# A change to a kernel

A Trainium2 kernel in raw Bass. Each change is traced through the code before it is run; then its result is given, and at the end why.

## The inputs

From the reference program:

~~~python
D_MODEL = 1024
BATCH = 1
SEQ = 512
DEPTH = 1
DEC_BATCH = 8
DEC_SEQ = 4
PAST_LEN = 2048
PAGE_SIZE = 128
ATT_HEADS = 8
ATT_KV_HEADS = 2
ATT_HEAD_DIM = 64
ATT_GROUP = ATT_HEADS // ATT_KV_HEADS
WINDOW = 128
ROPE_THETA = 10000.0
DN_HEADS = 4
DN_HEAD_DIM = 128
CONV_WIDTH = 4
DN_CHUNK = 64
MEM_LEN = 256
X_HEADS = 4
X_HEAD_DIM = D_MODEL // X_HEADS
N_KEYS = 128
N_EXPERTS = N_KEYS * N_KEYS
PEER_HEADS = 8
PEER_QDIM = 256
PEER_TOPK = 16
PEER_BLOCK = 128
LN_EPS = 1e-5
RMS_EPS = 1e-6
NEG_INF = -1e30
DEEPNORM_ALPHA = (2 * DEPTH) ** 0.25
DEEPNORM_BETA = (8 * DEPTH) ** -0.25
ATT_Q = ATT_HEADS * ATT_HEAD_DIM
ATT_KV = ATT_KV_HEADS * ATT_HEAD_DIM
DN_W = DN_HEADS * DN_HEAD_DIM
MIX_WIDTH = ATT_Q + DN_W
CONV_CH = 3 * DN_W
IN_SIZES = (ATT_Q, ATT_KV, ATT_KV, CONV_CH, DN_HEADS, DN_HEADS, DN_W)
IN_SPLITS = tuple(int(s) for s in np.cumsum(IN_SIZES)[:-1])
kernel_name = 'hymba_swa_gdn_peer_step'
~~~

The reference program's inputs, by name, type and shape:

~~~text
x_prompt: float32 [1, 512, 1024]
x_sample: float32 [8, 4, 1024]
cache_swa_k: float32 [1, 8, 128, 2, 64]
cache_swa_v: float32 [1, 8, 128, 2, 64]
state_dn: float32 [1, 8, 4, 128, 128]
state_dn_conv: float32 [1, 8, 3, 1536]
cache_mem_k: float32 [1, 8, 256, 4, 256]
cache_mem_v: float32 [1, 8, 256, 4, 256]
mem_prompt: float32 [1, 256, 1024]
w_in: float32 [1, 1024, 2824]
w_conv: float32 [1, 4, 1536]
dn_a_log: float32 [1, 4]
dn_dt_bias: float32 [1, 4]
dn_norm_g: float32 [1, 128]
attn_sinks: float32 [1, 8]
w_o: float32 [1, 1024, 1024]
ln1_g: float32 [1, 1024]
ln1_b: float32 [1, 1024]
w_cq: float32 [1, 1024, 1024]
w_ck: float32 [1, 1024, 1024]
w_cv: float32 [1, 1024, 1024]
w_co: float32 [1, 1024, 1024]
ln2_g: float32 [1, 1024]
ln2_b: float32 [1, 1024]
w_pq: float32 [1, 1024, 8, 256]
peer_keys1: float32 [1, 128, 128]
peer_keys2: float32 [1, 128, 128]
peer_u: float32 [1, 16384, 1024]
peer_v: float32 [1, 16384, 1024]
ln3_g: float32 [1, 1024]
ln3_b: float32 [1, 1024]
~~~

## The kernel

This version passes the check below. Parts that the changes do not touch are left out, as marked.

~~~python
from contextlib import ExitStack
import concourse.bass as bass
from concourse import mybir
F32 = mybir.dt.float32
F32R = mybir.dt.float32r
U32 = mybir.dt.uint32
ALU = mybir.AluOpType
ACT = mybir.ActivationFunctionType
AX = mybir.AxisListType.X
P = 128
D = 1024
KD = D // P
SEQ = 512
NB, NL = 8, 4
SAMP = NB * NL
TOK = SEQ + SAMP
# ... lines 17 to 24 left out
NK = 128
# ... lines 26 to 57 left out
A_XT = A_X + NT * D
A_FREE = A_XT + KD * TOK
# ... lines 60 to 104 left out
def words(c, at, *shape, rows=P):
    n = 1
    for s in shape:
        n *= s
    start = max(x for x in c.tensors if x <= at)
    v = c.tensors[start][0:rows, at - start:at - start + n]
    return shaped(v, *shape)
# ... lines 112 to 118 left out
def over(ap, axis, shape):
    return ap.unsqueeze(axis).broadcast_to(shape)
# ... lines 121 to 124 left out
HI, LO = 0, 1
QUADS = P // SAMP
def plain(ap):
    return ap.bitcast(F32)
def rounded(c, name, at, *shape):
    n = 1
    for s in shape:
        n *= s
    base = c.nc.lookup_mloc(c.tensors[0]).addr
    return shaped(c.nc.alloc_sbuf_tensor_at(name, [P, n], F32R, offset=base + 4 * at, align_bytes=16)[:, :], *shape)
def passes3(pe, out, weights, moving, start=True, stop=True):
    last = len(weights) - 1
    for k, (w, m) in enumerate(zip(weights, moving)):
        pe.matmul(out, w[HI], m[HI], start=start and k == 0, stop=False)
        pe.matmul(out, w[HI], m[LO], start=False, stop=False)
        ins = pe.matmul(out, w[LO], m[HI], start=False, stop=stop and k == last)
# ... lines 141 to 147 left out
A_HA = A_FREE
# ... lines 149 to 156 left out
A_RING = A_PXL + KD * TOK
W_RING = 3
PIECE = 2 * P
SLOT = KD * (PIECE + 8)
# ... lines 161 to 189 left out
def phase_project(c):
    nc, d = c.nc, c.dram
    xa = words(c, A_X, NT, D)
    xh, xl = rounded(c, "projected_x_high", A_XT, KD, TOK), rounded(c, "projected_x_low", A_PXL, KD, TOK)
# ... lines 194 to 199 left out
    raw = [words(c, A_RING + SLOT * i, SLOT) for i in range(W_RING)]
    low = [rounded(c, f"w_in_low{i}", A_RING + SLOT * i, SLOT) for i in range(W_RING)]
    high = [rounded(c, f"w_in_high{i}", A_RING + SLOT * (W_RING + i), SLOT) for i in range(W_RING)]
# ... lines 203 to 208 left out
    first = {item[1]: g for g, item in reversed(list(enumerate(plan)))}
    second = {p: next(g for g, item in enumerate(plan) if item[1] == p and g > first[p]) for p in range(len(PIECES))}
# ... lines 211 to 222 left out
    with nc.Block(no_gpsimd_drain=True) as block:
        @block.sync
        def _(sp):
# ... lines 226 to 228 left out
            def load_piece(p):
                c0, w = PIECES[p]
                sp.dma_start(piece(raw, p), d.w_in[0].rearrange("(k p) c -> p k c", p=P)[:, :, c0:c0 + w]).then_inc(piece_in[p % W_RING], 16)
# ... lines 232 to 254 left out
        def _(pe):
            pe.wait_ge(ident_in, 16)
            for g, item in enumerate(plan):
                if XG <= g - 8:
                    pe.wait_ge(evacuated, g - 7)
                elif g >= 8:
                    pe.wait_ge(x_lo, g - 7)
                kind, p = item[0], item[1]
                if p is not None and first[p] == g:
# ... lines 264 to 272 left out
                elif kind == "state":
# ... lines 274 to 276 left out
                elif kind == "conv":
# ... lines 278 to 281 left out
                elif kind == "turn":
# ... lines 283 to 286 left out
                elif kind == "new":
# ... lines 288 to 296 left out
        def _(act):
# ... lines 298 to 300 left out
            def split(p):
# ... lines 302 to 304 left out
                act.copy(piece(high, p), piece(raw, p)).then_inc(w_hi, 1)
            for g, item in enumerate(plan):
# ... lines 307 to 315 left out
                elif kind == "state":
                    act.copy(cw[:], src[:, 0:CCH * 28].rearrange("p (c j) -> p c j", j=28)).then_inc(evacuated, 1)
                    split(1)
                elif kind == "conv":
# ... lines 320 to 328 left out
                elif kind == "turn":
# ... lines 330 to 333 left out
                elif kind == "new":
                    q = item[2]
                    act.copy(nco[:, 512 * q:512 * q + 512], src[0:27]).then_inc(evacuated, 1)
                else:
# ... lines 338 to 344 left out
                    elif at > C_B:
# ... lines 346 to 354 left out
        def _(v):
            step = c.dve_step.on(v)
            def split(p):
                v.wait_ge(w_hi, p + 1)
                v.tensor_tensor(piece(low, p), piece(raw, p), plain(piece(high, p)), ALU.subtract).then_inc(w_lo, 1)
            v.memset(hc[:, :, 0:3], 0.0)
            v.memset(hd[:, 4, :], 0.0).then_inc(pads, 1)
            for g in range(XG):
# ... lines 363 to 365 left out
                v.tensor_tensor(xl[:, 4 * h:4 * h + 4, cols], bank(c, g % 8, 4 * r).rearrange("p (k t) -> p k t", k=4),
                                plain(xh[:, 4 * h:4 * h + 4, cols]), ALU.subtract).then_inc(x_lo, 1)
# ... lines 368 to 425 left out
assert W_SW1 + 224 <= A_NEWC and A_ROW + 108 <= A_FREE
# ... lines 427 to 430 left out
def phase_window(c):
# ... lines 432 to 449 left out
    memh, meml = rounded(c, "mem_high", A_MEMT, KD, MEM), rounded(c, "mem_low", A_XT, KD, MEM)
    w_mem = [words(c, a, KD, XD) for a in W_RAW]
    w_meml = [rounded(c, f"mem_weight_low{i}", a, KD, XD) for i, a in enumerate(W_RAW)]
    w_memh = [rounded(c, f"mem_weight_high{i}", a, KD, XD) for i, a in enumerate(W_HIGH)]
# ... lines 454 to 471 left out
    with nc.Block(no_gpsimd_drain=True) as block:
# ... lines 473 to 713 left out
        def _(v):
            step = c.dve_step.on(v)
            def keep_q(n, o, no):
                v.wait_ge(turned, no)
                v.tensor_copy(qt[:, 0:4, tile_cols(n)], bank(c, o).rearrange("p (j t) -> p j t", j=4)).then_inc(q_out, 1)
            def low_memory(i):
                v.wait_ge(mem_hi, i + 1)
                part = slice(4 * (i % 2), 4 * (i % 2) + 4), slice(P * (i // 2), P * (i // 2) + P)
                v.tensor_tensor(meml[:, *part], bank(c, 6 + i % 2).rearrange("p (k t) -> p k t", k=4), plain(memh[:, *part]), ALU.subtract).then_inc(mem_lo, 1)
            def split(i):
                v.wait_ge(w_hi, i + 1)
                v.tensor_tensor(w_meml[i % M_RING], w_mem[i % M_RING], plain(w_memh[i % 2]), ALU.subtract).then_inc(w_lo, 1)
# ... lines 726 to 835 left out
def phase_delta(c):
# ... lines 837 to 890 left out
    with nc.Block(no_gpsimd_drain=True) as block:
# ... lines 892 to 901 left out
        def _(pe):
# ... lines 903 to 945 left out
            def first(i):
# ... lines 947 to 972 left out
            for i in range(len(items) + 1):
                if i < len(items):
                    first(i)
# ... lines 976 to 1273 left out
M_G = A_FREE
# ... lines 1275 to 1303 left out
def phase_cross(c):
# ... lines 1305 to 1307 left out
    xh, xl = rounded(c, "x_high", A_XT, KD, TOK), rounded(c, "x_low", M_XL, KD, TOK)
    w_o = [words(c, M_WO + 2 * D * i, 2, D) for i in range(4)]
    w_oh, w_ol = ([rounded(c, f"w_o_{x}{i}", a + 2 * D * i, 2, D) for i in range(4)] for x, a in (("high", M_WOH), ("low", M_WO)))
    w_cq = [words(c, a, KD, 2 * P) for a in CQ_RAW]
    w_cql = [rounded(c, f"w_cq_low{i}", a, KD, 2 * P) for i, a in enumerate(CQ_RAW)]
    w_cqh = [rounded(c, f"w_cq_high{i}", a, KD, 2 * P) for i, a in enumerate(CQ_HIGH)]
    mkt, mv, mk = words(c, M_MKT, KD, MEM), words(c, M_MV, 2, D), words(c, M_CQ3, 2, D)
    w_co, w_coh, w_col = [None] * KD, [None] * KD, [None] * KD
    for k0, at, n in X_CO_LOW:
        raw, low = words(c, at, n, D), rounded(c, f"w_co_low{k0}", at, n, D)
        for k in range(n):
            w_co[k0 + k], w_col[k0 + k] = raw[:, k], low[:, k]
    for k0, at, n in X_CO_HIGH:
        high = rounded(c, f"w_co_high{k0}", at, n, D)
        for k in range(n):
            w_coh[k0 + k] = high[:, k]
    q, ol = words(c, X_Q, KD, TOK), rounded(c, "o_low", X_OL, KD, TOK)
# ... lines 1325 to 1347 left out
    k_in, v_in = [s(f"mem_k_in{i}") for i in range(2)], [s(f"mem_v_in{b}") for b in range(NB)]
# ... lines 1349 to 1363 left out
    with nc.Block(no_gpsimd_drain=True) as block:
        @block.sync
        def _(sp):
# ... lines 1367 to 1382 left out
            def load_values(b):
                sp.dma_start(vs[b % 6], d.cache_mem_v[0, b].rearrange("(m p) h c -> p m (h c)", p=P)).then_inc(v_in[b], 16)
# ... lines 1385 to 1410 left out
        def _(pe):
# ... lines 1412 to 1562 left out
            for b in range(NB):
                pe.wait_ge(v_in[b], 16)
# ... lines 1565 to 1584 left out
        def _(act):
            def keep_turned(sem, no, at, h, n, o):
                r = ROWS[n]
                act.wait_ge(sem, no + 1)
# ... lines 1589 to 1694 left out
        def _(v):
            step = c.dve_step.on(v)
            def low_turned(no, h, n, o):
                r = ROWS[n]
                v.wait_ge(x_hi, no + 1)
                cols = tile_cols(n)
                v.tensor_tensor(xl[:, 4 * h:4 * h + 4, cols], bank(c, o, 4 * r).rearrange("p (k t) -> p k t", k=4), plain(xh[:, 4 * h:4 * h + 4, cols]),
                                ALU.subtract).then_inc(x_lo, 1)
            v.wait_ge(x_hi, 1)
            v.tensor_tensor(xl[:, 0:4, SEQ:TOK], sample_mix, plain(xh[:, 0:4, SEQ:TOK]), ALU.subtract).then_inc(x_lo, 1)
            for j, (n, h) in enumerate(MIX_TURNS):
                low_turned(j + 1, h, n, j % 8)
            for p in range(4):
                v.wait_ge(wo_hi, p + 1)
                v.tensor_tensor(w_ol[p], w_o[p], plain(w_oh[p]), ALU.subtract).then_inc(wo_lo, 1)
# ... lines 1710 to 1717 left out
            def split_cq(p):
                v.wait_ge(cq_hi, p + 1)
                v.tensor_tensor(w_cql[p], w_cq[p], plain(w_cqh[p]), ALU.subtract).then_inc(cq_lo, 1)
# ... lines 1721 to 1761 left out
            def split_co(k):
                v.wait_ge(co_hi, k + 1)
                v.tensor_tensor(w_col[k], w_co[k], plain(w_coh[k]), ALU.subtract).then_inc(co_lo, 1)
# ... lines 1765 to 1783 left out
            for g in range(KD):
                v.wait_ge(o_hi, g + 1)
                v.tensor_tensor(ol[:, g, 0:SEQ], bank(c, g % 4), plain(xh[:, g, 0:SEQ]), ALU.subtract).then_inc(o_lo, 1)
# ... lines 1787 to 1802 left out
            v.tensor_tensor(ol[:, :, SEQ:TOK], bank(c, 4, KD * SAMP).rearrange("p (c t) -> p c t", c=KD), plain(xh[:, :, SEQ:TOK]),
# ... lines 1804 to 1810 left out
F_SC = A_FREE
# ... lines 1812 to 1818 left out
def phase_scores(c):
# ... lines 1820 to 1830 left out
    PAIRS = 3
    with nc.Block(no_gpsimd_drain=True) as block:
# ... lines 1833 to 1842 left out
        def _(pe):
# ... lines 1844 to 1848 left out
            def queries(h):
                pe.wait_ge(w_lo, h + 1)
                for i in range(4):
# ... lines 1852 to 1856 left out
                    ins = passes3(pe, bank(c, i, HALF), [[wr[:, h % 2, x, k, NK * ch:NK * ch + NK] for x in (HI, LO)] for k in range(KD)],
                                  [[xr[:, x, k, cols] for x in (HI, LO)] for k in range(KD)])
# ... lines 1859 to 1903 left out
        def _(v):
            for k in range(KD):
                v.wait_ge(x_hi, k + 1)
                v.tensor_tensor(xr[:, LO, k], xt[:, k], plain(xr[:, HI, k]), ALU.subtract).then_inc(x_lo, 1)
            def split(h):
                v.wait_ge(w_hi, h + 1)
                v.tensor_tensor(wr[:, h % 2, LO], w[:, h % 4], plain(wr[:, h % 2, HI]), ALU.subtract).then_inc(w_lo, 1)
# ... lines 1911 to 1922 left out
TG = 32
GT = 3
DN = SEQ - P
OCT = 8
BF16 = mybir.dt.bfloat16
DENSE = DN // P
NTG = DN // TG
# ... lines 1930 to 1933 left out
BEFORE = NQ - QT * NTG - 1
EACH = QG // (QT * UG)
PAIRS = PH * TOPK
PAIRS_EACH = PAIRS // QUADS
ROWSETS = PAIRS_EACH + PAIRS
# ... lines 1939 to 1944 left out
H_B = H_V + 3 * 256
H_K = H_B + 6 * 128
H_X = H_K + NT * 3 * 128
# ... lines 1948 to 1950 left out
H_C = H_G + 2 * UG * DN
H_RX = H_C + PH * WIDE
P_IDS = A_FREE - 2 * ROWSETS
P_HID = P_IDS + ROWSETS
assert H_RX + D <= P_IDS
F_GST = (F_SC, F_SC + NK * TG)
SEARCHED = A_FREE + 2 * KD * TOK + NT * 16 * NK + 4 * D + 6 * 4 * P + TOK
OUTPUTS = A_FREE + 4 * 4 * D + 4 * 4 * TOK
V_FIRST = A_FREE + 2 * KD * TOK
GATES_FIRST = SEARCHED + H_V - F_SC_END
F_LAST = F_SC + 4 * 16 * NK
assert 2 * NK * TG <= F_LAST - F_SC and 2 * DN <= H_K - H_V and 4 * DN <= PH * 256
SLOTS = (F_LAST, F_LAST + D, H_R, H_R + D, H_RX)
RING = len(SLOTS)
def after(eng, sem, n):
    if not isinstance(n, int) or n > 0:
        eng.wait_ge(sem, n)
UNROLL = 2
def span(eng, first, stop, body):
    assert (stop - first) % UNROLL == 0
    with eng.Fori(first, stop - UNROLL + 1, UNROLL) as i:
        body(i, first % 2)
        for more in range(1, UNROLL):
            body(i + more, (first + more) % 2)
def looped(eng, first, stop, last, body):
    for i in range(first):
        body(i, i % 2)
    span(eng, first, stop, body)
    for i in range(stop, last):
        body(i, i % 2)
def loads(i, slot):
    return 16 * (i // 2 + 1) if isinstance(i, int) else (i - slot) * 8 + 16
GATES_AT = 25
DOT_EVERY, LOW_EVERY = 2.2, 4.7
DOTS_BY = {4: 0, GT: 16, 0: 32, 1: 46, 2: 59}
def phase_hidden(c):
    nc, d = c.nc, c.dram
    xr = shaped(c.xr[:, :], 2, KD, TOK)
    xa, sc = words(c, A_X, NT, D), words(c, F_SC, NT, 16, NK)
    u, hid = words(c, H_U, 2, UG, D), words(c, H_G, 2, UG, DN)
    utr = shaped(c.utr[:, :], 2, 2, KD, P)
    best, where, keys16 = words(c, H_V, 16, 16), words(c, H_V + 256, 256).bitcast(U32), words(c, H_V + 512, 128).bitcast(BF16)
    where = where.rearrange("p (g k) -> p g k", g=16)
    cand, hot16 = words(c, H_C, PH, WIDE), words(c, H_E, 2 * D).bitcast(BF16)
    row = [words(c, H_B + 128 * i, 128) for i in range(6)]
    top, pair, hi, lo, hif, lof = row[0], row[1].bitcast(U32), row[2].bitcast(U32), row[3].bitcast(U32), row[4], row[5]
    tail, second = row[2], row[3]
    places = words(c, H_B + 512, 2, PAIRS)
    kept, kt = words(c, H_K, NT, 3, 128), words(c, H_T, 4, DN)
    gate, inv = words(c, H_V, DN), words(c, H_V + DN, DN)
    firm = plain(c.hot[:, :])
    hot2, gated = [firm[:, 0:OCT * P], firm[:, 2 * OCT * P:3 * OCT * P]], [firm[:, OCT * P:2 * OCT * P], words(c, H_HOT, OCT * P)]
    gst = [words(c, a, NK, TG) for a in F_GST]
    ident, iota, one_head = cst(c, K_ID, P), cst(c, K_IOTA, NK), cst(c, K_HEAD, P)
    xs, ring = words(c, H_X, D), [words(c, a, D) for a in SLOTS]
    small = plain(c.gate_hi[:, :])
    eid, head_sum, gates_of = small[:, 0:PAIRS], small[:, PAIRS:PAIRS + PH], {4: small[:, 256:384], GT: small[:, 384:512]}
    ids, hid_s = words(c, P_IDS, ROWSETS).bitcast(U32), words(c, P_HID, ROWSETS)
    s = c.sem
# ... lines 2010 to 2016 stand in the diff
        ("first_v", V_FIRST, (4, D)), ("first_gates", GATES_FIRST, (NTG, 4, TG)), ("first_hidden", GATES_FIRST + 4 * DN, (4, DN)))]
    turned, ut_kept, ut_low, hid_done, gelu_done = (s("expert_" + x) for x in ("u_turned", "u_kept", "u_low_set", "hidden_done", "gelu_done"))
    picked, pairs_turned, pairs_out, exps, sums, gates_set = (s("peer_" + x) for x in (
        "tile_picked", "pairs_turned", "pairs_turned_out", "gate_exps", "gate_sums", "gates_set"))
    hot_set, hot_first, made, gkept = s("gated_one_hots_set"), s("first_one_hots_set"), s("gates_made"), s("gates_kept")
    xs_in, ids_set, exp_s, gelu_s = s("sample_x_in"), s("expert_ids_set"), s("gathered_gate_exps"), s("gathered_gelu")
    row_in, row_used, gated_s = [s(f"expert_row_in{i}") for i in range(RING)], s("expert_row_used"), s("gathered_gates_set")
    u_rows = d.peer_u[0].rearrange("(b a) d -> a b d", a=P)
    def token_groups(eng, group, tokens):
        def body(tg, slot):
            for i in range(QT):
                for b in range(UG):
                    group(tg * QT + (BEFORE + i), (BEFORE + i) % 2, b)
                    tokens(tg, slot, i * UG + b)
        looped(eng, 2, NTG - 2, NTG, body)
    with nc.Block(no_gpsimd_drain=True) as block:
        @block.sync
        def _(sp):
            def load(q, slot):
                after(sp, turned, q * UG - UG)
                sp.dma_start(u[:, slot], u_rows[:, bass.ds(q * UG, UG)]).then_inc(u_in[slot], 16)
            def group(q, slot, b):
                if b == 0:
                    if not isinstance(q, int) or q + 1 < NQ:
                        load(q + 1, 1 - slot)
                else:
                    if not isinstance(q, int) or q > 0:
                        store(q - 1, 1 - slot)
            def store(q, slot):
                sp.wait_ge(gelu_done, q * UG + UG)
                sp.dma_start(c.hidden_dram[:, bass.ds(q * UG, UG), 0:DN], hid[:, slot]).then_inc(hid_stored[slot], 16)
            def store_gates(tg, slot):
                sp.wait_ge(gkept, tg * QG + QG)
                sp.dma_start(c.gates_dram[:, bass.ds(tg, 1)].rearrange("p g k t -> p (g k) t"), gst[slot]).then_inc(gates_stored[slot], 16)
# ... lines 2051 to 2056 stand in the diff
            looped(sp, 3, BEFORE, BEFORE, lambda q, slot: [group(q, slot, b) for b in range(UG)])
# ... lines 2058 to 2074 stand in the diff
        @block.tensor
        def _(pe):
            def turn(n, slot, b):
                after(pe, ut_low, n - 1)
                for k in range(KD):
                    ins = pe.transpose(bank(c, 4 * b, D)[:, P * k:P * k + P], u[:, slot, b, P * k:P * k + P], ident)
                ins.then_inc(turned, 1)
            def hidden(n, b, between, afterwards):
                pe.wait_ge(ut_kept, n + 1)
                after(pe, gelu_done, n - 1)
                o = bank(c, 2 + b, DN)
                for k in range(KD):
                    pe.matmul(o, utr[:, b, HI, k], xr[:, HI, k, 0:DN], start=(k == 0), stop=False)
                    pe.matmul(o, utr[:, b, HI, k], xr[:, LO, k, 0:DN], start=False, stop=False)
                between()
                pe.wait_ge(ut_low, n + 1)
                for k in range(KD):
                    ins = pe.matmul(o, utr[:, b, LO, k], xr[:, HI, k, 0:DN], start=False, stop=(k == KD - 1))
                ins.then_inc(hid_done, 1)
                afterwards()
            def nothing():
                pass
            def group(q, slot, b, between=nothing, afterwards=nothing):
                n = q * UG + b
                if b == 0:
                    turn(n + 1, slot, 1)
                elif not isinstance(q, int) or q + 1 < NQ:
                    pe.wait_ge(u_in[1 - slot], loads(q + 1, 1 - slot))
                    turn(n + 1, 1 - slot, 0)
                hidden(n, b, between, afterwards)
            def tokens(tg, i):
                g = tg * QG + i
                slot, first = i // 2 % 2, i % 2 * 4
                if first == 0:
                    pe.wait_ge(hot_set, tg * (QG // 2) + (i // 2 + 1))
                after(pe, gkept, g - 1)
                for t in range(4):
                    cols = slice(P * (first + t), P * (first + t) + P)
                    ins = pe.matmul(bank(c, 6 + i % 2)[:, P * t:P * t + P], hot2[slot][:, cols], gated[slot][:, cols], start=True, stop=True)
                ins.then_inc(made, 1)
            def sums_of_gates():
                pe.wait_ge(exps, 1)
                pe.matmul(bank(c, 6, DN), one_head, gate, start=True, stop=True).then_inc(sums, 1)
# ... lines 2118 to 2129 left out
            def body(tg, slot):
                for i in range(QT):
                    for b in range(UG):
                        at = (i * UG + b) * EACH
                        group(tg * QT + (BEFORE + i), (BEFORE + i) % 2, b, lambda: tokens(tg, at), lambda: tokens(tg, at + 1))
            looped(pe, 2, NTG - 2, NTG, body)
# ... lines 2136 to 2138 left out
        def _(act):
            def keep(n, b):
                after(act, hid_done, n - 1)
                act.wait_ge(turned, n + 1)
                act.copy(utr[:, b, HI], bank(c, 4 * b, D).rearrange("p (k a) -> p k a", k=KD)).then_inc(ut_kept, 1)
            def group(q, slot, b):
                n = q * UG + b
                if b == 0 or not isinstance(q, int) or q + 1 < NQ:
                    keep(n + 1, 1 - b)
                if b == 0:
                    after(act, hid_stored[slot], loads(q, slot) - 16)
                act.wait_ge(hid_done, n + 1)
                act.activation(hid[:, slot, b], bank(c, 2 + b, DN), ACT.Gelu_apprx_tanh).then_inc(gelu_done, 1)
# ... lines 2152 to 2154 left out
            def tokens(tg, slot, j):
                if j == 0:
                    after(act, gates_stored[slot], loads(tg, slot) - 16)
                for i in range(EACH * j, EACH * j + EACH):
                    act.wait_ge(made, tg * QG + (i + 1))
                    act.copy(gst[slot][:, :, 4 * i:4 * i + 4].rearrange("p k t -> p t k"), bank(c, 6 + i % 2).rearrange("p (t k) -> p t k", t=4)).then_inc(gkept, 1)
# ... lines 2161 to 2164 left out
            for i, n in enumerate((4, GT)):
# ... lines 2166 to 2177 left out
            act.wait_ge(row_used, ROWSETS)
            act.activation(hid_s, hid_s, ACT.Gelu_apprx_tanh).then_inc(gelu_s, 1)
        @block.gpsimd
        def _(pool):
            pool.wait_ge(ids_set, 1)
            for no in range(ROWSETS):
                i = no % RING
                if no == PAIRS_EACH:
                    pool.wait_ge(ids_set, 2)
                after(pool, row_used, no - RING + 1)
                pool.indirect_dma_start(out=ring[i], out_offset=None, in_=d.peer_u[0],
                                        in_offset=bass.IndirectOffsetOnAxis(ap=ids[:, no:no + 1], axis=0)).then_inc(row_in[i], 16)
        @block.vector
        def _(v):
            step = c.dve_step.on(v)
            lows, dots, spent = [0], [0], [0.0, 0.0]
            def low():
                n = lows[0]
                v.wait_ge(ut_kept, n + 1)
                v.tensor_tensor(utr[:, n % 2, LO], bank(c, 4 * (n % 2), D).rearrange("p (k a) -> p k a", k=KD), plain(utr[:, n % 2, HI]),
                                ALU.subtract).then_inc(ut_low, 1)
                lows[0] += 1
            def dot():
                no = dots[0]
                v.wait_ge(row_in[no % RING], 16 * (no // RING + 1))
                v.scalar_tensor_tensor(ring[no % RING], ring[no % RING], 1.0, xs if no < PAIRS_EACH else xa[:, GT], ALU.mult, ALU.mult,
                                       accum_out=hid_s[:, no:no + 1]).then_inc(row_used, 1)
# ... lines 2205 to 2288 left out
            for i in range(QUADS):
                r = slice(SAMP * i, SAMP * i + SAMP)
                ins = v.tensor_copy(ids[r, 0:PAIRS_EACH], eid[r, PAIRS_EACH * i:PAIRS_EACH * i + PAIRS_EACH])
            ins.then_inc(ids_set, 1)
            v.wait_ge(xs_in, 16 * QUADS)
            pick(GT, DOTS_BY[GT]).then_inc(picked, 1)
            v.wait_ge(picked, 2)
            step(v.scalar_tensor_tensor(tail, kept[:, GT, 0], float(NK), kept[:, GT, 1], ALU.mult, ALU.add))
            v.tensor_copy(ids[:, PAIRS_EACH:], tail).then_inc(ids_set, 1)
            for n in range(3):
                pick(n, DOTS_BY[n]).then_inc(picked, 1)
                v.wait_ge(picked, n + 3)
                if n == 1:
# ... lines 2302 to 2304 left out
                    step(divided(GT, 1))
            while lows[0] < UG * BEFORE:
                low()
            v.wait_ge(sums, 1)
            step(v.reciprocal(inv, bank(c, 6, DN)))
            v.tensor_tensor(kt[:, 3], gate, inv, ALU.mult).then_inc(gates_set, 1)
            v.wait_ge(gates_set, 1)
            low()
            before, octets = dots[0], NTG * QG // 2 + 3
            for o in range(NTG * QG // 2):
                t0, slot = OCT * o, o % 2
                after(v, made, 2 * (o - 1))
                keys, k2 = over(iota, 1, [P, OCT, NK]), hot2[slot].rearrange("p (t k) -> p t k", t=OCT)
                k1 = gated[slot].rearrange("p (t k) -> p t k", t=OCT)
                v.tensor_tensor(k1, keys, over(kt[:, 0, t0:t0 + OCT], 2, [P, OCT, NK]), ALU.is_equal).then_inc(hot_first, 1)
                v.tensor_tensor(k2, keys, over(kt[:, 1, t0:t0 + OCT], 2, [P, OCT, NK]), ALU.is_equal)
                v.wait_ge(hot_first, o + 1)
                v.tensor_tensor(k1, k1, over(kt[:, 3, t0:t0 + OCT], 2, [P, OCT, NK]), ALU.mult).then_inc(hot_set, 1)
                if lows[0] < NK:
                    low()
                while dots[0] < min(ROWSETS, before - (before - ROWSETS) * (o + 1) // octets):
                    dot()
            while lows[0] < NK:
                low()
            while dots[0] < ROWSETS:
                dot()
            v.wait_ge(gelu_s, 1)
            v.tensor_tensor(hid_s[:, PAIRS_EACH:], hid_s[:, PAIRS_EACH:], gates_of[GT], ALU.mult).then_inc(gated_s, 1)
            for i in range(QUADS):
                r = slice(SAMP * i, SAMP * i + SAMP)
                v.tensor_tensor(hid_s[r, 0:PAIRS_EACH], hid_s[r, 0:PAIRS_EACH], gates_of[4][r, PAIRS_EACH * i:PAIRS_EACH * i + PAIRS_EACH], ALU.mult).then_inc(gated_s, 1)
# ... lines 2336 to 2342 stand in the diff
O_GH = O_H1 + GB * DN
# ... lines 2344 to 2357 stand in the diff
    xa = words(c, A_X, NT, D)
    vv, gated = words(c, O_V, 2, 2, D), words(c, O_GH, 2, DN)
    assert nc.lookup_mloc(c.tensors[A_FREE]).addr - nc.lookup_mloc(c.tensors[0]).addr == 4 * OUTPUTS
    first, *handed = c.handed
# ... lines 2362 to 2375 stand in the diff
    row_in, row_used = [s(f"value_row_in{i}") for i in range(V_RING)], s("value_row_used")
    norm_in, quads_added = s("last_gain_and_bias_in"), s("sample_quads_added")
    var_set, std_set, y_set, stored = (s("last_" + x) for x in ("variance_set", "deviation_set", "half_tile_set", "y_stored"))
    v_rows = d.peer_v[0].rearrange("(b a) d -> a b d", a=P)
    STATIC, TAIL = 4, 4
    ORDER = [GT, 4, 0, 1, 2]
    place = {n: i for i, n in enumerate(ORDER)}
# ... lines 2383 to 2388 stand in the diff
            def body(g, slot):
                if isinstance(g, int) and g == 0:
# ... lines 2391 to 2397 stand in the diff
                sp.dma_start(gt[slot].rearrange("p g b t -> p g (b t)"),
                             c.gates_dram[:, :, bass.ds(g * GB, GB)].rearrange("p g b t -> p g (b t)")).then_inc(g_in[slot], 16)
                sp.dma_start(ht[slot], c.hidden_dram[:, bass.ds(g * GB, GB), 0:DN]).then_inc(h_in[slot], 16)
# ... lines 2401 to 2408 stand in the diff
            looped(sp, STATIC, NG - TAIL, NG, body)
            for i, n in enumerate(ORDER):
                dst = d.y_prompt[0, P * n:P * n + P] if n < 4 else d.y_sample.rearrange("b l d -> (b l) d")
                for h in range(2):
                    cols = slice(512 * h, 512 * h + 512)
                    sp.wait_ge(y_set, 2 * i + h + 1)
                    sp.dma_start(dst[:, cols], xa[0:ROWS[n], n, cols]).then_inc(stored, 16)
            sp.wait_ge(stored, 16 * 2 * NT)
        @block.tensor
        def _(pe):
            def product(slot, b, x, y, t, start=False, stop=False):
                for h in range(2):
                    ins = pe.matmul(bank(c, 2 * t + h), gr[:, slot, x, DN * b + P * t:DN * b + P * t + P], vr[:, slot, y, D * b + 512 * h:D * b + 512 * h + 512],
                                    start=start, stop=stop)
                return ins
            def body(g, slot):
                if isinstance(g, int) and g == NG - 1:
                    return
                for b in range(GB):
                    n = g * GB + b
                    pe.wait_ge(v_hi, n + 1)
                    pe.wait_ge(g_hi, n + 1)
                    for t in range(DENSE):
                        product(slot, b, HI, HI, t, start=isinstance(n, int) and n == 0)
                    pe.wait_ge(v_lo, n + 1)
                    for t in range(DENSE):
                        product(slot, b, HI, LO, t)
                    pe.wait_ge(g_lo, n + 1)
                    for t in range(DENSE):
                        ins = product(slot, b, LO, HI, t)
                    ins.then_inc(out_done, 1)
                    if isinstance(n, int) and n in X_AT:
# ... lines 2441 to 2445 left out
                                ins = pe.matmul(bank(c, 2 * t + h), one, x[:, 512 * h:512 * h + 512], start=False, stop=False)
                        ins.then_inc(x_added, 1)
                    if isinstance(n, int) and n == SUM_AT:
                        pe.wait_ge(row_used, ROWSETS)
                        for h in range(2):
                            ins = pe.matmul(bank(c, 6 + h, rows=SAMP), cst(c, K_SEL, SAMP), acc[:, 512 * h:512 * h + 512], start=True, stop=True)
                        ins.then_inc(quads_added, 1)
            looped(pe, STATIC, NG - TAIL, NG, body)
            for t in range(DENSE):
                for b in range(GB):
                    n, slot = (NG - 1) * GB + b, (NG - 1) % 2
                    if t == 0:
                        pe.wait_ge(v_lo, n + 1)
                        pe.wait_ge(g_lo, n + 1)
                    product(slot, b, HI, HI, t)
                    product(slot, b, HI, LO, t)
                    ins = product(slot, b, LO, HI, t, stop=b == GB - 1)
                ins.then_inc(tile_out, 1)
            pe.wait_ge(tile_out, DENSE)
        @block.scalar
        def _(act):
            def deviation(n):
                r = ROWS[n]
                act.wait_ge(var_set, place[n] + 1)
                act.activation(root[0:r, n:n + 1], mean[0:r, n, 1:2], ACT.Sqrt, bias=eps[0:r]).then_inc(std_set, 1)
            jobs = {ROWS_BY + 2: lambda: deviation(GT), ROWS_BY + 5: lambda: deviation(4)}
            def body(g, slot):
                for b in range(GB):
                    n = g * GB + b
                    after(act, out_done, n - 7)
# ... lines 2476 to 2485 stand in the diff
                    if isinstance(n, int) and n in X_AT:
                        t = X_AT[n]
                        if t == 0:
                            act.copy(one, ident).then_inc(one_set, 1)
                        else:
                            act.wait_ge(x_added, t)
                        act.activation(xh, xa[:, t], ACT.Identity, scale=ALPHA).then_inc(x_hi, 1)
                    if isinstance(n, int) and n in jobs:
                        jobs[n]()
            act.wait_ge(eps_set, 1)
            looped(act, STATIC, NG - TAIL, NG, body)
            for t in range(DENSE):
                deviation(t)
        @block.gpsimd
# ... lines 2500 to 2516 stand in the diff
                    else:
                        ins = v.scalar_tensor_tensor(into, row, g, into, ALU.mult, ALU.add)
                    ins.then_inc(row_used, 1)
                added[0] = max(added[0], min(upto, ROWSETS))
            def statistics(n, halves):
                r = ROWS[n]
                for h in range(2):
                    ins = v.bn_stats(stats[0:r, n].rearrange("p (h s) -> p h s", h=2)[:, h], halves[h])
                step(ins)
                v.bn_aggr(mean[0:r, n], stats[0:r, n]).then_inc(var_set, 1)
            def centred(n, x):
                r = ROWS[n]
                v.wait_ge(norm_in, 32)
                v.wait_ge(var_set, place[n] + 1)
                step(v.scalar_tensor_tensor(xa[0:r, n], x, mean[0:r, n, 0:1], gain[0:r], ALU.subtract, ALU.mult))
            def finished(n):
                r = ROWS[n]
                v.wait_ge(std_set, place[n] + 1)
                step(v.reciprocal(root[0:r, n:n + 1], root[0:r, n:n + 1]))
                for h in range(2):
                    x = xa[0:r, n, 512 * h:512 * h + 512]
                    v.scalar_tensor_tensor(x, x, root[0:r, n:n + 1], bias[0:r, 512 * h:512 * h + 512], ALU.mult, ALU.add).then_inc(y_set, 1)
            def halves_of(x):
                return [x[:, 512 * h:512 * h + 512] for h in range(2)]
            def tile3():
                v.wait_ge(row_used, ROWSETS)
                step(v.scalar_tensor_tensor(xa[:, GT], xa[:, GT], ALPHA, acc_g, ALU.mult, ALU.add))
                statistics(GT, halves_of(xa[:, GT]))
            def samples():
                x = xa[0:SAMP, 4]
                v.wait_ge(quads_added, 1)
                for h, part in enumerate(halves_of(x)):
                    ins = v.scalar_tensor_tensor(part, part, ALPHA, bank(c, 6 + h, rows=SAMP), ALU.mult, ALU.add)
                step(ins)
                statistics(4, halves_of(x))
# ... lines 2552 to 2558 stand in the diff
                slot = g % 2
                if g == 0:
                    v.wait_ge(c.first_gated, 48)
                elif b == 0:
                    v.wait_ge(g_in[slot], 16 * (g // 2 + slot))
                    v.wait_ge(h_in[slot], 16 * (g // 2 + slot))
                after(v, g_lo, n - 1)
                v.tensor_tensor(gated[:, b % 2].rearrange("p (g t) -> p g t", t=TG), ht[slot][:, b].rearrange("p (g t) -> p g t", t=TG),
                                gt[slot][:, :, b], ALU.mult).then_inc(gated_set, 1)
# ... lines 2568 to 2574 stand in the diff
                values(-(-(n - 1) * ROWSETS // (ROWS_BY - 1)))
                v.wait_ge(g_hi, n + 1)
                v.tensor_tensor(gr[:, slot, LO, DN * b:DN * b + DN], gated[:, b % 2], plain(gr[:, slot, HI, DN * b:DN * b + DN]),
                                ALU.subtract).then_inc(g_lo, 1)
                if n in X_AT:
                    t = X_AT[n]
                    v.wait_ge(x_hi, t + 1)
# ... lines 2582 to 2587 stand in the diff
                centred(t, c.ps[:, 1024 * t:1024 * t + 1024])
                finished(t)
            v.wait_ge(y_set, 2 * NT)
def phase_finish(c):
    pass
_INS = ["x_prompt", "x_sample", "cache_swa_k", "cache_swa_v", "state_dn", "state_dn_conv", "cache_mem_k", "cache_mem_v",
        "mem_prompt", "w_in", "w_conv", "dn_a_log", "dn_dt_bias", "dn_norm_g", "attn_sinks", "w_o", "ln1_g", "ln1_b",
        "w_cq", "w_ck", "w_cv", "w_co", "ln2_g", "ln2_b", "w_pq", "peer_keys1", "peer_keys2", "peer_u", "peer_v",
        "ln3_g", "ln3_b"]
_OUTS = [("y_prompt", (1, SEQ, D)), ("y_sample", (NB, NL, D)), ("swa_k_prompt", (1, 1, P, 2, HD)),
         ("swa_v_prompt", (1, 1, P, 2, HD)), ("dn_state_prompt", (1, 1, DNH, DK, DK)), ("dn_conv_prompt", (1, 1, 3, CONV)),
         ("mem_k_prompt", (1, 1, MEM, XH, D // XH)), ("mem_v_prompt", (1, 1, MEM, XH, D // XH)),
         ("swa_k_sample", (1, NB, P, 2, HD)), ("swa_v_sample", (1, NB, P, 2, HD)),
         ("dn_state_sample", (1, NB, DNH, DK, DK)), ("dn_conv_sample", (1, NB, 3, CONV))]
def run_phases(c, phases):
    nc = c.nc
    for phase in phases:
        own = []
        c.sem = lambda name: own.append(nc.alloc_semaphore(name)) or own[-1]
        phase(c)
        nc.clear_and_free_semaphores(own)
        nc.all_engine_barrier()
def hymba_step(nc, dram):
    with ExitStack() as ctx:
        c = Program(nc, dram)
        c.shared_sem = lambda name: ctx.enter_context(nc.semaphore(name))
        c.ps = ctx.enter_context(nc.psum_tensor("ps", [P, 8 * 512], F32))
        c.dve_step = Steps(c.shared_sem("dve_step"))
        c.act_step = Steps(c.shared_sem("act_step"))
        c.gates_dram = nc.dram_tensor("gates", (P, NTG, NK, TG), F32)[:, :, :, :]
        c.hidden_dram = nc.dram_tensor("hidden", (P, NK, TOK), F32)[:, :, :]
        c.tensors = {0: ctx.enter_context(nc.sbuf_tensor("kept", [P, A_FREE], F32))}
# ... lines 2620 to 2624 left out
        with ExitStack() as layer:
            memory(layer, "layer", A_FREE, ARENA)
# ... lines 2627 to 2640 left out
        with ExitStack() as outputs:
            c.vr = high_low(outputs, "v_high_low", 4 * GB * D)
            c.gr = high_low(outputs, "gated_high_low", 4 * GB * TOK)
            memory(outputs, "outputs", A_FREE, O_END)
            run_phases(c, (phase_combine,))
        with ExitStack() as finish:
            memory(finish, "last_norm", A_FREE, A_FREE + 3 * D)
# ... lines 2648 to 2665 left out
~~~

## The check

Each version is built for the chip and then run in the instruction-level simulator with its race detector on. The run must end, and the outputs must be finite and agree with the reference within bounds. A version can fail by a data race, a semaphore race, a deadlock, NaN or inf, wrong values, a read of memory that it has not written, or a refusal by the build. The simulator fills memory that was never written with NaN and refuses most reads of bytes that still belong to an earlier tile.

## Change 1, to the kernel above

~~~diff
--- before.py
+++ after.py
@@ -2010,7 +2010,7 @@
     u_in, gates_stored = ([s(f"{x}{i}") for i in range(2)] for x in ("expert_u_in", "gates_stored"))
     hid_stored = c.hid_stored = [c.shared_sem(f"hidden_stored{i}") for i in range(2)]
     c.first_v, c.first_gated = c.shared_sem("first_expert_v_in"), c.shared_sem("first_gates_in")
-    v_rows = d.peer_v[0].rearrange("(b a) d -> a b d", a=P)
+    v_rows, gates_moved = d.peer_v[0].rearrange("(b a) d -> a b d", a=P), s("first_gates_moved")
     where_is = lambda x: (nc.lookup_mloc(c.tensors[x]).addr - nc.lookup_mloc(c.tensors[0]).addr) // 4
     assert where_is(F_SC) == V_FIRST + F_SC - F_GST[0] and where_is(F_SC_END) == SEARCHED
     v_first, gates_first, hid_first = c.handed = [plain(rounded(c, name, at, *shape)) for name, at, shape in (
@@ -2051,6 +2051,24 @@
             def tokens(tg, slot, j):
                 if j == 1 and (not isinstance(tg, int) or tg > 0):
                     store_gates(tg - 1, 1 - slot)
+                if isinstance(tg, int) and tg == NTG - 1:
+                    first_values(j)
+            def first_values(j):
+                if j == 1:
+                    sp.wait_ge(gates_set, 1)
+                    sp.dma_start(gates_first[:, NTG - 2], gst[0][:, 0:4]).then_inc(gates_moved, 16)
+                if j == 2:
+                    for i in range(2):
+                        sp.wait_ge(hid_stored[i], 16)
+                        sp.wait_ge(gates_stored[i], 16 * (NTG // 2 - 1))
+                    sp.dma_start(hid_first, c.hidden_dram[:, 0:4, 0:DN]).then_inc(c.first_gated, 16)
+                    sp.dma_start(gates_first[:, 0:NTG - 2].rearrange("p g b t -> p g (b t)"),
+                                 c.gates_dram[:, 0:NTG - 2, 0:4].rearrange("p g b t -> p g (b t)")).then_inc(c.first_gated, 16)
+                if j == 3:
+                    sp.wait_ge(gates_moved, 16)
+                    sp.wait_ge(gates_stored[0], 16 * (NTG // 2))
+                    for e in range(2):
+                        sp.dma_start(v_first[:, 2 * e:2 * e + 2], v_rows[:, 2 * e:2 * e + 2]).then_inc(c.first_v, 16)
             load(0, 0)
             for i in range(QUADS):
                 sp.dma_start(xs[SAMP * i:SAMP * i + SAMP], xa[0:SAMP, 4]).then_inc(xs_in, 16)
@@ -2058,17 +2076,7 @@
             token_groups(sp, group, tokens)
             group(NQ - 1, 1, 0)
             group(NQ - 1, 1, 1)
-            sp.wait_ge(gates_stored[0], 16 * (NTG // 2))
-            for e in range(2):
-                sp.dma_start(v_first[:, 2 * e:2 * e + 2], v_rows[:, 2 * e:2 * e + 2]).then_inc(c.first_v, 16)
             store_gates(NTG - 1, (NTG - 1) % 2)
-            for i in range(2):
-                sp.wait_ge(hid_stored[i], 16)
-            sp.wait_ge(gates_set, 1)
-            sp.dma_start(hid_first, c.hidden_dram[:, 0:4, 0:DN]).then_inc(c.first_gated, 16)
-            sp.wait_ge(gates_stored[1], 16 * (NTG // 2 - 1))
-            sp.dma_start(gates_first[:, 0:NTG - 1].rearrange("p g b t -> p g (b t)"),
-                         c.gates_dram[:, 0:NTG - 1, 0:4].rearrange("p g b t -> p g (b t)")).then_inc(c.first_gated, 16)
             sp.dma_start(gates_first[:, NTG - 1], gst[1][:, 0:4]).then_inc(c.first_gated, 16)
             store(NQ - 1, 1)
             sp.wait_ge(gates_stored[1], 16 * (NTG // 2))
@@ -2336,7 +2344,7 @@
             v.wait_ge(gated_s, 1 + QUADS)
 GB = 4
 NG = NK // GB
-V_RING = 4
+V_RING = 8
 O_V = A_FREE
 O_G1 = O_V + 2 * 2 * D
 O_H1 = O_G1 + GB * DN
@@ -2344,14 +2352,20 @@
 O_BIAS = O_GH + 2 * DN
 O_G0 = A_FREE + GATES_FIRST - OUTPUTS
 O_R = O_G0 + 2 * GB * DN
-O_END = O_R + (V_RING - 1) * D
+O_END = O_R + 3 * D
 assert O_BIAS + D <= O_G0
 O_A = A_XT
 O_AG = O_A + D
 O_RX = O_AG + D
 O_ST = O_RX + D
 assert O_ST + NT * 16 + 1 <= P_IDS and K_SWA + D <= K_IOTA
-ROWS_BY = 116
+ROWS_BY = 118
+FEW = 12
+def row_slot(no):
+    if no < FEW:
+        return no % 4, no // 4 + 1
+    i = (no - FEW) % V_RING
+    return i, (no - FEW) // V_RING + 1 + (FEW // 4 if i < 4 else 0)
 X_LOW = 4 * GB * DN
 def phase_combine(c):
     nc, d = c.nc, c.dram
@@ -2362,14 +2376,15 @@
     gt, ht = [handed[0], words(c, O_G1, NTG, GB, TG)], [handed[1], words(c, O_H1, GB, DN)]
     vr, gr = shaped(c.vr[:, :], 2, 2, GB * D), shaped(c.gr[:, 0:X_LOW], 2, 2, GB * DN)
     xh, xl, one = (c.gr[:, a:a + n] for a, n in ((X_LOW, D), (X_LOW + D, D), (X_LOW + 2 * D, P)))
-    ring = [words(c, a, D) for a in (O_R, O_R + D, O_R + 2 * D, O_RX)]
+    ring = [words(c, a, D) for a in (O_R, O_R + D, O_R + 2 * D, O_RX, *(O_V + D * i for i in range(2 * 2)))]
     acc, acc_g = words(c, O_A, D), words(c, O_AG, D)
     ids, gate_q = words(c, P_IDS, ROWSETS).bitcast(U32), words(c, P_HID, ROWSETS)
     gain, bias = cst(c, K_SWA, D), words(c, O_BIAS, D)
     stats, mean, root, eps = words(c, O_ST, NT, 12), words(c, O_ST + NT * 12, NT, 2), words(c, O_ST + NT * 14, NT), words(c, O_ST + NT * 15, 1)
     ident = cst(c, K_ID, P)
     s = c.sem
-    v_in, g_in, h_in = ([s(f"{x}_in{i}") for i in range(2)] for x in ("expert_v", "gates", "hidden"))
+    g_in, h_in = ([s(f"{x}_in{i}") for i in range(2)] for x in ("gates", "hidden"))
+    v_in = [[s(f"expert_v_in{i}{e}") for e in range(2)] for i in range(2)]
     v_hi, v_lo, gated_set, g_hi, g_lo, out_done, tile_out = (s("expert_" + x) for x in (
         "v_high_set", "v_low_set", "gated", "gated_high_set", "gated_low_set", "out_done", "tile_out"))
     x_hi, x_lo, x_added, one_set, eps_set = (s(x) for x in ("x3_high_set", "x3_low_set", "x3_added", "identity_rounded", "eps_set"))
@@ -2383,6 +2398,11 @@
     X_AT = {2: 0, 5: 1, 8: 2}
     SUM_AT = ROWS_BY + 1
     assert GB * (NG - TAIL) <= ROWS_BY and X_LOW + 2 * D + P <= 4 * GB * TOK
+    raw_at = [plain(rounded(c, f"raw_v{i}", A_FREE + GB * D * (2 * i + LO), GB, D)) for i in range(2)]
+    def raw_v(g, slot, b):
+        if isinstance(g, int) and g < 2:
+            return first[:, b] if g == 0 else vv[:, b // 2, b % 2]
+        return raw_at[slot][:, b]
     with nc.Block(no_gpsimd_drain=True) as block:
         @block.sync
         def _(sp):
@@ -2391,7 +2411,7 @@
                     return
                 if isinstance(g, int) and g == 1:
                     for e in range(2):
-                        sp.dma_start(vv[:, e], v_rows[:, GB + 2 * e:GB + 2 * e + 2]).then_inc(v_in[e], 16)
+                        sp.dma_start(vv[:, e], v_rows[:, GB + 2 * e:GB + 2 * e + 2]).then_inc(v_in[slot][e], 16)
                     for i in range(2):
                         sp.wait_ge(c.hid_stored[i], 16 * (NQ // 2))
                 after(sp, gated_set, (g - 1) * GB)
@@ -2401,8 +2421,8 @@
                 if isinstance(g, int) and g == 1:
                     return
                 for e in range(2):
-                    sp.wait_ge(v_lo, (g - 1) * GB + (2 * e + 2))
-                    sp.dma_start(vv[:, e], v_rows[:, bass.ds(g * GB + 2 * e, 2)]).then_inc(v_in[e], 16)
+                    sp.wait_ge(out_done, (g - 2) * GB + (2 * e + 2))
+                    sp.dma_start(raw_at[slot][:, 2 * e:2 * e + 2], v_rows[:, bass.ds(g * GB + 2 * e, 2)]).then_inc(v_in[slot][e], 16)
                 if isinstance(g, int) and g == 2:
                     sp.dma_start(gain, d.ln3_g[0].partition_broadcast(P)).then_inc(norm_in, 16)
                     sp.dma_start(bias, d.ln3_b[0].partition_broadcast(P)).then_inc(norm_in, 16)
@@ -2476,10 +2496,10 @@
                     if isinstance(g, int) and g == 0:
                         act.wait_ge(c.first_v, 32)
                     elif b % 2 == 0:
-                        act.wait_ge(v_in[b // 2], g * 16)
+                        act.wait_ge(v_in[slot][b // 2], (g + slot) * 8)
                     if isinstance(n, int) and n == GB:
                         act.wait_ge(v_lo, GB)
-                    raw = first[:, b] if isinstance(g, int) and g == 0 else vv[:, b // 2, b % 2]
+                    raw = raw_v(g, slot, b)
                     act.copy(vr[:, slot, HI, D * b:D * b + D], raw).then_inc(v_hi, 1)
                     act.wait_ge(gated_set, n + 1)
                     act.copy(gr[:, slot, HI, DN * b:DN * b + DN], gated[:, b % 2]).then_inc(g_hi, 1)
@@ -2500,17 +2520,22 @@
         def _(pool):
             pool.wait_ge(c.hid_stored[1], 16 * (NQ // 2))
             for no in range(ROWSETS):
-                after(pool, row_used, no - V_RING + 1)
-                pool.indirect_dma_start(out=ring[no % V_RING], out_offset=None, in_=d.peer_v[0],
-                                        in_offset=bass.IndirectOffsetOnAxis(ap=ids[:, no:no + 1], axis=0)).then_inc(row_in[no % V_RING], 16)
+                i, times = row_slot(no)
+                if times > 1:
+                    pool.wait_ge(row_used, no - 3 if no < FEW + V_RING else no - V_RING + 1)
+                elif i == 4:
+                    pool.wait_ge(v_lo, 2 * GB)
+                pool.indirect_dma_start(out=ring[i], out_offset=None, in_=d.peer_v[0],
+                                        in_offset=bass.IndirectOffsetOnAxis(ap=ids[:, no:no + 1], axis=0)).then_inc(row_in[i], 16)
         @block.vector
         def _(v):
             step = c.dve_step.on(v)
             added = [0]
             def values(upto):
                 for no in range(added[0], min(upto, ROWSETS)):
-                    row, into, g = ring[no % V_RING], acc if no < PAIRS_EACH else acc_g, gate_q[:, no:no + 1]
-                    v.wait_ge(row_in[no % V_RING], 16 * (no // V_RING + 1))
+                    i, times = row_slot(no)
+                    row, into, g = ring[i], acc if no < PAIRS_EACH else acc_g, gate_q[:, no:no + 1]
+                    v.wait_ge(row_in[i], 16 * times)
                     after(v, row_used, no)
                     if no in (0, PAIRS_EACH):
                         ins = v.tensor_scalar(into, row, g, None, ALU.mult)
@@ -2552,7 +2577,7 @@
             def rest(n):
                 centred(n, xa[0:ROWS[n], n])
                 finished(n)
-            jobs = {ROWS_BY + 1: tile3, ROWS_BY + 3: lambda: rest(GT), ROWS_BY + 4: samples, ROWS_BY + 6: lambda: rest(4)}
+            jobs = {ROWS_BY + 1: tile3, ROWS_BY + 3: lambda: rest(GT), ROWS_BY + 4: samples}
             v.memset(eps, LN_EPS).then_inc(eps_set, 1)
             for n in range(NK):
                 g, b = n // GB, n % GB
@@ -2568,7 +2593,7 @@
                 v.wait_ge(v_hi, n + 1)
                 if n == GB:
                     v.wait_ge(v_lo, GB)
-                raw = first[:, b] if g == 0 else vv[:, b // 2, b % 2]
+                raw = raw_v(g, slot, b)
                 v.tensor_tensor(vr[:, slot, LO, D * b:D * b + D], raw, plain(vr[:, slot, HI, D * b:D * b + D]), ALU.subtract).then_inc(v_lo, 1)
                 if n == 2:
                     v.wait_ge(c.hid_stored[1], 16 * (NQ // 2))
@@ -2582,6 +2607,7 @@
                     v.scalar_tensor_tensor(xl, xa[:, t], ALPHA, plain(xh), ALU.mult, ALU.subtract).then_inc(x_lo, 1)
                 if n in jobs:
                     jobs[n]()
+            rest(4)
             for t in range(DENSE):
                 v.wait_ge(tile_out, t + 1)
                 statistics(t, [bank(c, 2 * t + h) for h in range(2)])
~~~

### Trace

1. The hunks, in order.
 - Hidden phase: new semaphore `gates_moved`.
 - SP `tokens` calls `first_values(j)` at tg = NTG-1, filling `gates_first`, `hid_first`, `v_first`.
 - The DMAs that filled these leave the tail; one for `gates_first[:, NTG - 1]` stays.
 - `V_RING` 4 to 8; `O_END` keeps 3*D; `ROWS_BY` 116 to 118; `row_slot` is new.
 - Combine: ring slots 4 to 7 lie at `O_V`, over `vv`; `v_in` becomes four semaphores.
 - `raw_at`/`raw_v`: raw V rows are loaded at A_FREE + 4096*(2i+1).
 - SP: `v_in[slot][e]`; the wait on `v_lo` becomes one on `out_done`.
 - ACT: new count `(g + slot) * 8` and new raw source.
 - Pool and `values`: `row_slot`.
 - Vector: `rest(4)` moves after the loop; raw source via `raw_v`.

2. Numbers. DN = 384, NTG = 12, GB = 4, NG = 32, PAIRS = 128, PAIRS_EACH = 32, ROWSETS = 160. From the code's use, QG is 8 and a token group has four parts, j = 0..3. `looped(eng, 2, NTG - 2, NTG, body)` runs tg 10 and 11 as Python ints, so the `isinstance` test fires exactly at tg = 11.

3. j = 1, tg = 11. `store_gates(tg - 1, 1 - slot)` runs first: it waits gkept 88 and stores gst[0]. Then gst[0][:, 0:4] goes to `gates_first[:, 10]`. Does ACT still write gst[0]? Group 10 is complete at gkept 88, and group 11 uses gst[1]. Both DMAs only read gst[0]. `gates_first` as a whole covers the old gate, inv and row areas, starting at H_V; this slice lies in the row areas. `sp.wait_ge(gates_set, 1)` stands before it, the same guard the removed tail had. Shapes are [P, 4, 32] on both sides.

4. j = 2. `wait_ge(gates_stored[i], 16 * (NTG // 2 - 1))` asks 80. For i = 1 the stores of 1, 3, 5, 7, 9 give 80, and store 11 is not yet issued by this same queue. For i = 0 store 10 is already in flight: can its partial increments meet the 80 while store 8 lags? The Trainium skill's DMA page warns of exactly that when two DMAs share a semaphore. But ACT waits `loads(tg, slot) - 16` = 80 before writing gst[0] for tg = 10, and SP waited gkept 88 before issuing store 10. So 80 was reached before that issue. The read of gates_dram[:, 0:10] needs groups 0 to 9, all stored. `hid_first` reads rows 0 to 3, the stores q = 0 and 1; hid_stored reaches 16 on each slot before a slot's second use, by the ACT wait before reusing `hid`. Ordered.

5. j = 3. `v_first` has 4096 words, and by the printed assert it lies exactly where gst[0] lies. Readers of gst[0] are store 10 and the `gates_moved` copy; the waits are gates_stored[0] 96 (six stores) and gates_moved 16. Both full counts are required. ACT is meanwhile writing gst[1], the next 4096 words, so it is disjoint. This closes.

6. `first_gated`: hid 16, gates 16, and the kept DMA of group 11 16, total 48, which the Vector wait `c.first_gated, 48` matches. Groups 0..9, 10 and 11 together fill `gates_first`. `first_v` gets 32, as ACT waits. No new SP wait depends on a later SP instruction, so no cycle appears here.

7. `raw_at`. The assert puts the outputs arena at 4*OUTPUTS, that is A_FREE plus 16384 words of `vr` plus 8704 of `gr`. `vr` is laid out slot, HI/LO, GB*D, so A_FREE + 4096 and A_FREE + 12288 are the LO halves of slots 0 and 1. Raw rows thus land in the LO buffer, and the Vector subtract works in place: out and in0 are the same bytes element by element. By the Trainium skill's VectorE page tensor_tensor has no 2x_2P mode, so the half-split hazard does not arise. The DMA side is an F32 view, so nothing is cast.

8. Reuse of LO. g = 2: `out_done` 2 then 4, that is b 0,1 then 2,3 of g = 0, and the DMA writes 2e:2e+2. g = 3 asks 6 and 8, the end of g = 1. g = 31 asks 118 and 120, the end of g = 29; PE increments up to 124. Does anything else still read the old bytes? ACT's raw read precedes v_hi, Vector's precedes v_lo, and PE waits both before out_done. The skill states matmuls complete in program order, so the final increment covers the HI,LO products.

9. `v_first` spans A_FREE + 8704 to 12800, over slot 1's HI and the start of its LO. Writes there for g = 1 come after `v_lo, GB` on both ACT and Vector, lines which remain. raw_at[1] is first filled at g = 3, later still. raw_at[0], 4096 to 8192, is clear of it.

10. `v_in` counts. g = 1, slot 1: (1+1)*8 = 16, one DMA into v_in[1]. g = 2: 16, the first on v_in[0]. g = 3: 32. g = 4: 32. g = 31: 256, sixteen DMAs (odd g 1..31). g = 30: 240, fifteen. Each next DMA on a semaphore follows an out_done that implies ACT had met the previous count.

11. Does SP starve the pipeline? At g it waits for the PE end of g-2, while the rows and gates of g-1 are already issued. PE of g-2 needs only its own v_hi, v_lo, g_hi, g_lo, and ACT may run up to `out_done, n - 7`. No cycle.

12. Ring. no = 0..11 use slots 0..3, times 1..3. no = 12: slot 0, times 4, wait row_used 9; the previous holder was 8. no = 16: slot 4, times 1, wait v_lo 8. no = 20: slot 0, times 5, wait 13, previous holder 12. no = 24: slot 4, times 2, wait 17, holder 16. no = 159: slot 3, times 22, wait 152, holder 151. Slots 5 to 7 at first use follow the v_lo wait on the Pool queue.

13. Slots 4 to 7 overlay `vv`. `vv` is read only for g = 1, by ACT and by Vector, and v_lo 8 follows both for n = 7. Could Vector need row 16 before it reaches n = 7? `values` asks ceil((n-1)*160/117) rows; the seventeenth is asked at n = 13. Before then only rows 0..15 are needed, in the four old slots. No deadlock.

14. Tail. At n = 118 `values` reaches 160; tile3 and PE's SUM_AT are at 119; ACT's deviations at 120 and 123; rest(GT) at 121, samples at 122. var_set counts 1 then 2 precede their ACT waits. `rest(4)` after the loop needs std_set 2, set at n = 123, and precedes tile 0's statistics, so y_set keeps ORDER. The assert 112 <= 118 holds.

15. Forecast: no fault follows from the printed lines. The riskiest access is the raw V DMA into the LO half that PE was reading, closed by `sp.wait_ge(out_done, (g - 2) * GB + (2 * e + 2))`; next is the overlay of `vv`, closed by `pool.wait_ge(v_lo, 2 * GB)`. The version is expected to pass.

Verdict before the run: it passes the check (chance of passing: 85 in 100).

### Result

The version passed the check. It also gave the right result on a Trainium2 chip.

## Why change 1 passed

A near version failed with a semaphore race:

~~~text
SemaphoreRace: SP (I-13289) increments semaphore 102:expert_v_in0 from 16 to 32 and is not ordered after Activation (I-14376)'s wait for it >= 16, which can be met by SP (I-13279) (incremented it to 16) and also by this update: on hardware the wait may pass after either.
~~~

From that version to this one (the hunks that bear on the fault; one other is left out):

~~~diff
--- before.py
+++ after.py
@@ -2361,4 +2361,10 @@
 assert O_ST + NT * 16 + 1 <= P_IDS and K_SWA + D <= K_IOTA
 ROWS_BY = 118
+FEW = 12
+def row_slot(no):
+    if no < FEW:
+        return no % 4, no // 4 + 1
+    i = (no - FEW) % V_RING
+    return i, (no - FEW) // V_RING + 1 + (FEW // 4 if i < 4 else 0)
 X_LOW = 4 * GB * DN
 def phase_combine(c):
@@ -2378,5 +2384,6 @@
     ident = cst(c, K_ID, P)
     s = c.sem
-    v_in, g_in, h_in = ([s(f"{x}_in{i}") for i in range(2)] for x in ("expert_v", "gates", "hidden"))
+    g_in, h_in = ([s(f"{x}_in{i}") for i in range(2)] for x in ("gates", "hidden"))
+    v_in = [[s(f"expert_v_in{i}{e}") for e in range(2)] for i in range(2)]
     v_hi, v_lo, gated_set, g_hi, g_lo, out_done, tile_out = (s("expert_" + x) for x in (
         "v_high_set", "v_low_set", "gated", "gated_high_set", "gated_low_set", "out_done", "tile_out"))
@@ -2405,5 +2412,5 @@
                 if isinstance(g, int) and g == 1:
                     for e in range(2):
-                        sp.dma_start(vv[:, e], v_rows[:, GB + 2 * e:GB + 2 * e + 2]).then_inc(v_in[e], 16)
+                        sp.dma_start(vv[:, e], v_rows[:, GB + 2 * e:GB + 2 * e + 2]).then_inc(v_in[slot][e], 16)
                     for i in range(2):
                         sp.wait_ge(c.hid_stored[i], 16 * (NQ // 2))
@@ -2416,5 +2423,5 @@
                 for e in range(2):
                     sp.wait_ge(out_done, (g - 2) * GB + (2 * e + 2))
-                    sp.dma_start(raw_at[slot][:, 2 * e:2 * e + 2], v_rows[:, bass.ds(g * GB + 2 * e, 2)]).then_inc(v_in[e], 16)
+                    sp.dma_start(raw_at[slot][:, 2 * e:2 * e + 2], v_rows[:, bass.ds(g * GB + 2 * e, 2)]).then_inc(v_in[slot][e], 16)
                 if isinstance(g, int) and g == 2:
                     sp.dma_start(gain, d.ln3_g[0].partition_broadcast(P)).then_inc(norm_in, 16)
@@ -2490,5 +2497,5 @@
                         act.wait_ge(c.first_v, 32)
                     elif b % 2 == 0:
-                        act.wait_ge(v_in[b // 2], g * 16)
+                        act.wait_ge(v_in[slot][b // 2], (g + slot) * 8)
                     if isinstance(n, int) and n == GB:
                         act.wait_ge(v_lo, GB)
@@ -2514,9 +2521,11 @@
             pool.wait_ge(c.hid_stored[1], 16 * (NQ // 2))
             for no in range(ROWSETS):
-                after(pool, row_used, no - V_RING + 1)
-                if no == 4:
+                i, times = row_slot(no)
+                if times > 1:
+                    pool.wait_ge(row_used, no - 3 if no < FEW + V_RING else no - V_RING + 1)
+                elif i == 4:
                     pool.wait_ge(v_lo, 2 * GB)
-                pool.indirect_dma_start(out=ring[no % V_RING], out_offset=None, in_=d.peer_v[0],
-                                        in_offset=bass.IndirectOffsetOnAxis(ap=ids[:, no:no + 1], axis=0)).then_inc(row_in[no % V_RING], 16)
+                pool.indirect_dma_start(out=ring[i], out_offset=None, in_=d.peer_v[0],
+                                        in_offset=bass.IndirectOffsetOnAxis(ap=ids[:, no:no + 1], axis=0)).then_inc(row_in[i], 16)
         @block.vector
         def _(v):
~~~

The easiest place to break was the raw-V semaphore. The SP wait before each raw load changed from `v_lo` of group g-1 to `sp.wait_ge(out_done, (g - 2) * GB + (2 * e + 2))`. That shows Activation only past group g-2.

The near version kept one semaphore per half. Group 1's load raised `expert_v_in0` to 16. Group 2's load waited only for `gated_set` 4 and out_done 2, both group 0 work, and raised it to 32. Nothing showed that Activation had passed its group 1 wait for 16. This is the message's pair: SP I-13289 taking it from 16 to 32, against Activation I-14376's wait. The destinations, `vv` and `raw_at[0]`, were separate.

Here `v_in[slot][e]` is shared only by groups of one parity, so the increment before group g's is group g-2's. Out_done for g-2 follows v_hi for g-2, which follows Activation's wait, so the lag fits. The counts `(g + slot) * 8` match: 16 at g = 1 and g = 2, 32 at g = 3, 256 at g = 31. The rule for these DMA increments: an increment must be ordered after a wait that an earlier value can meet, or after the increments which that wait counted.

Not shown by the run: the near version also likely deadlocks. Pool held row 4 for `v_lo` 8, while Vector needs five rows at n = 4, when v_lo is 5. `FEW = 12` moves the gated row to 16, first needed at n = 13.

The trace in hindsight. Step 10 decided it: each next DMA on a semaphore follows an out_done that implies Activation's earlier wait; its counts recount correctly. Step 13 rightly closed the ring overlay with row 16 at n = 13.

Step 11 is false in "needs only its own v_hi, v_lo, g_hi, g_lo": at n = 119, in g = 29, PE also has `pe.wait_ge(row_used, ROWSETS)`, 160 rows, and the `X_AT` branch may add waits, as some of its lines are left out. The 160 wait stands after n = 119's out_done increment, so SP's wait for 120 is unaffected. Step 2 inferred QG = 8 and four parts per token group from use, as their defining lines are left out.

The pass settles the cycle doubt for these shapes in the simulator; the chip run gave the right result.

To carry over. When a load's guard moves from the previous group to the one two back, check that each completion semaphore is shared only by groups that far apart, so the guard proves the consumer's earlier wait passed before the next increment, or that the next increment is ordered after those which that wait counted.
